# A change to a kernel

A Trainium2 kernel in raw Bass. Each change is traced through the code before it is run; then its result is given, and at the end why.

## The inputs

From the reference program:

~~~python
D_MODEL = 1024
BATCH = 1
SEQ = 512
DEPTH = 1
CHUNK = 64
MIX_WIDTH = D_MODEL
SGU_WIDTH = MIX_WIDTH // 2
SGU_HEADS = 8
SGU_HEAD_DIM = SGU_WIDTH // SGU_HEADS
SGU_BLOCK = 128
RWKV_WIDTH = MIX_WIDTH - SGU_WIDTH
RWKV_HEAD_DIM = 64
RWKV_HEADS = RWKV_WIDTH // RWKV_HEAD_DIM
DECAY_LORA = 64
ICLR_LORA = 64
GATE_LORA = 128
LNX_EPS = 64e-5
IN_WIDTH = 2 * SGU_WIDTH + 3 * RWKV_WIDTH
N_EXPERTS = 32
TOP_K = 4
D_EXPERT = D_MODEL
SWIGLU_ALPHA = 1.702
SWIGLU_LIMIT = 7.0
MOE_BLOCK = 128
RMS_EPS = 1e-5
LN_EPS = 1e-5
kernel_name = "hymba_sgu_rwkv7_moe_block"
_drawn_inputs = setup_inputs
def setup_inputs(seed: int = 0) -> dict:
    key = jax.random.key(seed)
    ks = iter(jax.random.split(key, 40))
    L, D = DEPTH, D_MODEL
    nrm = lambda shape, scale: jax.random.normal(next(ks), shape, jnp.float32) * scale
    gain = lambda shape: 1.0 + nrm(shape, 0.05)
    uni = lambda shape, lo, hi: jax.random.uniform(next(ks), shape, jnp.float32, lo, hi)
    return {
        "x": nrm((BATCH, SEQ, D), 1.0),
        "norm1_g": gain((L, D)),
        "w_in": nrm((L, D, IN_WIDTH), D ** -0.5),
        "sgu_ln_g": gain((L, SGU_WIDTH)),
        "sgu_ln_b": nrm((L, SGU_WIDTH), 0.05),
        "sgu_w": nrm((L, SGU_HEADS, SGU_BLOCK, SGU_BLOCK), SGU_BLOCK ** -0.5),
        "sgu_b": 1.0 + nrm((L, SGU_HEADS, SGU_BLOCK), 0.1),
        "mu_rkv": uni((L, 3, RWKV_WIDTH), 0.0, 1.0),
        "mu_wag": uni((L, 3, D), 0.0, 1.0),
        "decay_w0": uni((L, RWKV_WIDTH), -5.5, 1.0),
        "decay_w1": nrm((L, D, DECAY_LORA), D ** -0.5),
        "decay_w2": nrm((L, DECAY_LORA, RWKV_WIDTH), 0.5 * DECAY_LORA ** -0.5),
        "iclr_a0": nrm((L, RWKV_WIDTH), 0.1),
        "iclr_a1": nrm((L, D, ICLR_LORA), D ** -0.5),
        "iclr_a2": nrm((L, ICLR_LORA, RWKV_WIDTH), ICLR_LORA ** -0.5),
        "gate_g1": nrm((L, D, GATE_LORA), D ** -0.5),
        "gate_g2": nrm((L, GATE_LORA, RWKV_WIDTH), GATE_LORA ** -0.5),
        "k_k": 0.85 + nrm((L, RWKV_WIDTH), 0.05),
        "k_a": gain((L, RWKV_WIDTH)),
        "r_k": nrm((L, RWKV_HEADS, RWKV_HEAD_DIM), 0.1),
        "lnx_g": gain((L, RWKV_WIDTH)),
        "lnx_b": nrm((L, RWKV_WIDTH), 0.05),
        "w_out": nrm((L, MIX_WIDTH, D), MIX_WIDTH ** -0.5),
        "norm2_g": gain((L, D)),
        "router_w": nrm((L, D, N_EXPERTS), D ** -0.5),
        "router_b": nrm((L, N_EXPERTS), 0.01),
        "moe_w1": nrm((L, N_EXPERTS, D, 2 * D_EXPERT), D ** -0.5),
        "moe_b1": nrm((L, N_EXPERTS, 2 * D_EXPERT), 0.01),
        "moe_w2": nrm((L, N_EXPERTS, D_EXPERT, D), D_EXPERT ** -0.5),
        "moe_b2": nrm((L, N_EXPERTS, D), 0.01),
        "final_g": gain((D,)),
    }
def setup_inputs(seed=0):
    import zlib
    import numpy as np
    out = dict(_drawn_inputs(seed))
    spreads = {}
    factors = {'moe_b1': 8.0, 'moe_b2': 8.0}
    for name, (base, spread) in spreads.items():
        noise = np.random.default_rng([zlib.crc32(name.encode()), seed]).standard_normal(out[name].shape)
        drawn = base * np.exp(spread * noise) if base else spread * noise
        out[name] = __import__('jax').numpy.asarray(drawn.astype(out[name].dtype))
    for name, factor in factors.items():
        out[name] = (out[name] * factor).astype(out[name].dtype)
    return out
~~~

## The kernel

This version passes the check below. Parts that the changes do not touch are left out, as marked.

~~~python
from contextlib import ExitStack
import numpy as np
import concourse.bass as bass
from concourse import mybir
ACT = mybir.ActivationFunctionType
ALU = mybir.AluOpType
AX_X = mybir.AxisListType.X
F32 = mybir.dt.float32
F32R = mybir.dt.float32r
I32 = mybir.dt.int32
U32 = mybir.dt.uint32
P = 128
D = 1024
T = 512
NT = T // P
KD = D // P
SG = 512
NF = SG // P
H = 8
HD = 64
C = P
LEVELS = 6
E = 32
TOPK = 4
NOVF = (T * TOPK) // (P + 1)
NB = E + NOVF
NT1 = NB + 1
FE = 2 * D
# ... lines 29 to 31 left out
RMS_EPS = 1e-5
# ... lines 33 to 35 left out
    at, out = 0, {}
# ... lines 37 to 40 left out
CST, NCST = columns(("ident", P), ("tri", 2 * C), ("mask", 4 * C), ("below", P), ("lev1", P),
# ... lines 42 to 74 left out
class Chain:
    def __init__(self, eng, sem, base=0):
        self.eng, self.sem, self.base, self.n = eng, sem, base, 0
    def __call__(self, ins):
        ins.then_inc(self.sem, 1)
        self.n += 1
        self.eng.wait_ge(self.sem, self.base + self.n)
def program(nc, a):
    with ExitStack() as whole:
        sems = {}
        def sem(name):
            if name not in sems:
                sems[name] = whole.enter_context(nc.semaphore(name))
            return sems[name]
        def sb(stack, name, shape, dt=F32):
            return stack.enter_context(nc.sbuf_tensor(name, shape, dt))
        PS = whole.enter_context(nc.psum_tensor("PS", [P, 8, 512], F32))
        ring = sb(whole, "ring", [P, 12, FE])
        cst = sb(whole, "cst", [P, NCST])
# ... lines 94 to 99 stand in the diff
        ident = cst[:, CST["ident"]]
        xn_dram = nc.dram_tensor("xn_rows", [T, D], F32, kind="Internal").ap()
        h_dram = nc.dram_tensor("h_rows", [T, D], F32, kind="Internal").ap()
        y_dram = nc.dram_tensor("y_rows", [NB * P, D], F32, kind="Internal").ap()
        w1_rows = a["moe_w1"].rearrange("l e (k p) f -> l e k p f", p=P)
# ... lines 105 to 116 stand in the diff
    def v(name, n=None, i=0):
        s = VEC[name]
        return vec[:, s] if n is None else vec[:, s.start + n * i:s.start + n * i + n]
    flat = ring[:, :, :].rearrange("p a b -> p (a b)")
# ... lines 121 to 123 left out
    lora_w = flat[:, 20480:22528].rearrange("p (k n) -> p k n", k=KD)
    lora_s = flat[:, 22528:24576].rearrange("p (k n) -> p k n", k=KD)
# ... lines 126 to 133 left out
    at = 0
    am, at = lent(at, H, 4 * C)
    sgt, at = lent(at, SG)
    ar, at = lent(at, NF, 2, C)
    loopb, at = lent(at, 12, SG)
    assert at <= KD * 1536
    at = KD * 1536
    wsT, at = lent(at, H, C)
    ln_rows, at = lent(at, 2, SG)
    bs, at = lent(at, NF * C)
    at = 20480
    uT, at = lent(at, NF, T)
    vN, at = lent(at, NF, SG)
    at = 20480
    anv, at = lent(at, H, 2 * HD)
    pq, at = lent(at, H, 2 * HD)
    tb, at = lent(at, H, C)
    ub, at = lent(at, H, C)
    assert at <= 24576
    x_t = sb(st, "x_t", [P, 2, D])
    hnT = sb(st, "hnT", [P, KD, T + 1])
    yT = hnT[:, :, 0:T]
    pT = [sb(st, f"p{n}T", [P, NF, T + 1]) for n in "rkv"]
    rT, kT, vT = pT
    dT = sb(st, "dT", [P, 2, T])
    icT = sb(st, "icT", [P, NF, T])
# ... lines 160 to 182 stand in the diff
    rstd = small[:, NT:2 * NT]
    bnst = small[:, 16:16 + 6]
    bnag = small[:, 24:24 + 2 * NT]
    vr = small[:, 32:32 + NT]
    omka = small[:, 40:40 + NF]
# ... lines 188 to 194 left out
    x_rows = a["x"].rearrange("b (j p) d -> (b j) p d", p=P)
# ... lines 196 to 198 left out
    def hN(j):
        return kkT[:, :, :].rearrange("p a b -> p (a b)")[:, (j % 2) * D:(j % 2 + 1) * D] if j < 2 else \
            icT[:, :, :].rearrange("p a b -> p (a b)")[:, (j % 2) * D:(j % 2 + 1) * D]
    def xN(j):
        return sgN[:, :, :].rearrange("p a b -> p (a b)")[:, (j % 2) * D:(j % 2 + 1) * D] if j < 2 else \
            rT[:, :, :].rearrange("p a b -> p (a b)")[:, (j % 2) * D:(j % 2 + 1) * D]
# ... lines 205 to 210 stand in the diff
    r_at = {}
    at = 0
# ... lines 213 to 219 stand in the diff
    idxu = gateT[:, 0:NT * 8].bitcast(U32)
# ... lines 221 to 223 left out
    def at(j, first=0):
        return bass.ds(j * C + first, C)
# ... lines 226 to 230 left out
    exw = kT[:, :, :].rearrange("p a b -> p (a b)")[:, D:D + 16 * 2 * E].rearrange("p (i c) -> p i c", i=16)
    def xsq():
        return sgN[:, 0:2, :].rearrange("p a b -> p (a b)")
    def xsq2():
        return dT[:, :, :].rearrange("p a b -> p (a b)")
    block = st.enter_context(nc.Block())
    def f(n):
# ... lines 238 to 247 stand in the diff
        sp.dma_start(lora_g2[:, :], a["gate_g2"][0]).then_inc(sem("lora2_in"), 16)
        for j in range(2, NT):
            sp.wait_ge(sem("xs_done"), j - 1)
            sp.dma_start(x_t[:, j % 2, :], x_rows[j]).then_inc(sem(f"x_in{j % 2}"), 16)
        for k in range(KD):
            sp.dma_start(w_uv[:, k, :], w_in[:, k, 0:2 * SG]).then_inc(sem("w_uv_in"), 16)
# ... lines 254 to 261 stand in the diff
            sp.dma_start(ln_rows[:, i, :], a[name].broadcast_to([P, SG])).then_inc(sem("rows_in"), 16)
        for q in range(2):
            src = a["sgu_b"][0].rearrange("(f q) i -> q f i", q=2)[q].rearrange("(o f) i -> o f i", o=1)
            sp.dma_start(f(bs)[HD * q:HD * q + HD], src.broadcast_to([HD, NF, C])).then_inc(sem("bs_in"), 16)
        sp.wait_ge(sem("sgu_out"), NF)
# ... lines 267 to 277 stand in the diff
        for j in range(2, NT):
            sp.wait_ge(sem("h_done"), j - 1)
            sp.dma_start(x_t[:, j % 2, :], x_rows[j]).then_inc(sem(f"x_in{j % 2}"), 16)
        sp.wait_ge(sem("out_proj"), NT)
        for k in range(6, KD):
            sp.dma_start(ring[:, k, :], w1_rows[0, 0, k]).then_inc(sem(f"w_in{k}"), 16)
        for j in range(NT):
# ... lines 285 to 292 stand in the diff
        zeros(nc.gpsimd.memset(hnT[:, :, 0:1], 0.0))
# ... lines 294 to 297 left out
        zeros(nc.gpsimd.memset(blank[:, :], 0.0))
# ... lines 299 to 307 stand in the diff
        pool.wait_ge(sem("ln_var"), 1)
        nc.gpsimd.tensor_tensor(vr, vr, half[:, 0:NT], ALU.pow).then_inc(sem("ln_rs"), 1)
        pool.wait_ge(sem("ln_rs"), 1)
        pool.wait_ge(sem("kk_ss"), 1)
        nc.gpsimd.tensor_tensor(kkr, kks, half, ALU.pow).then_inc(sem("kk_rs"), 1)
# ... lines 313 to 316 left out
            nc.gpsimd.tensor_copy(sgt, sgN[:, bass.ds(j, 1), :].rearrange("p a b -> p (a b)")).then_inc(sem("sliced"), 1)
            pool.wait_ge(sem("sliced"), j * 3 + 1)
            pool.wait_ge(sem("v_turned"), j) if not first else pool.wait_ge(sem("sgu_moved"), 1)
            pool.sem_inc(sem("wait_only_pool"), 1)
            nc.gpsimd.tensor_copy(f(v_sl[:, :]), vT[:, :, at(j, 1)]).then_inc(sem("sliced"), 1)
            pool.wait_ge(sem("sliced"), j * 3 + 2)
# ... lines 323 to 325 left out
            nc.gpsimd.tensor_copy(gsl[:, :], gateT[:, at(j)]).then_inc(sem("sliced"), 1)
            pool.wait_ge(sem("sliced"), j * 3 + 3)
        def norm(j):
# ... lines 329 to 337 left out
            step(nc.gpsimd.tensor_tensor(y_b, y_b, y3, ALU.add))
            pool.wait_ge(sem("gate_out"), j + 1)
# ... lines 340 to 353 stand in the diff
        for j in range(NT):
# ... lines 355 to 361 left out
        def bank():
# ... lines 363 to 367 left out
        now, before = slice(1, T + 1), slice(0, T)
        pe.wait_ge(sem("lora_mixed"), 2)
# ... lines 370 to 427 left out
            m.then_inc(sem("kk_turned"), 1)
        assert use[0] == N_ACT_USES
        def log_decays(j, first=False):
            pe.wait_ge(sem("sliced"), j * 3 + 1)
# ... lines 432 to 467 left out
            pe.wait_ge(sem("sliced"), j * 3 + 2)
            pe.wait_ge(sem("state_read"), j + 1)
            turn(f(v_sl[:, :]), 4, "v_turned")
            pe.wait_ge(sem("prep"), j * 5 + 1)
            turn(ar[:, :, 0, :], 2)
            pe.wait_ge(sem("prep"), j * 5 + 3)
            pe.wait_ge(sem("exps"), j * 4 + 4)
            turn(f(b_t), 0)
            pe.wait_ge(sem("prep"), j * 5 + 4)
# ... lines 477 to 483 left out
                    pe.wait_ge(sem("y_read"), j + 1)
# ... lines 485 to 505 left out
        def outputs(j, last=False):
# ... lines 507 to 509 left out
                    pe.wait_ge(sem("sliced"), j * 3 + 3)
                    pe.matmul(PS[:, 6, :], gsl[:, :], lora_g2[:, :], start=True, stop=True).then_inc(sem("gate"), 1)
                if l == 4:
                    pe.wait_ge(sem("prep"), j * 5 + 5)
# ... lines 514 to 547 left out
            for h in range(H):
# ... lines 549 to 551 left out
                pe.matmul(yo, am[:, h, C:2 * C], pq[:, h, HD:2 * HD], start=True, stop=False, skip_group_check=True)
                pe.matmul(yo, am[:, h, 3 * C:4 * C], vNt[:, hv], start=False, stop=False, skip_group_check=True)
# ... lines 554 to 563 stand in the diff
        log_decays(0, first=True)
        products(0)
        with pe.Fori(0, NT - 1) as j:
            outputs(j)
# ... lines 568 to 598 stand in the diff
            for i in range(j):
# ... lines 600 to 604 left out
        pe.wait_ge(sem("ovf_b"), 1)
# ... lines 606 to 626 stand in the diff
            u = use[0]
# ... lines 628 to 631 left out
        nc.scalar.activation(ia[HD:P, :], b[HD:P, :], ACT.Copy).then_inc(sem("emptied"), 1)
# ... lines 633 to 646 left out
                act.wait_ge(sem("prep"), j * 5)
# ... lines 648 to 675 left out
        def outputs(j, last=False):
            for l in range(2, LEVELS):
                level(j, l)
                if l == 3:
                    act.wait_ge(sem("gate"), j + 1)
                    nc.scalar.activation(g_sb[:, :], PS[:, 6, :], ACT.Copy).then_inc(sem("gate_out"), 1)
            for i in range(2):
                act.wait_ge(sem("pq"), j * 2 + i + 1)
                nc.scalar.activation(pq[:, 4 * i:4 * i + 4, :].rearrange("p h t -> p (h t)"), PS[:, i, :], ACT.Copy).then_inc(sem("pq_out"), 1)
            if not last:
# ... lines 686 to 694 stand in the diff
            outputs(j)
# ... lines 696 to 711 stand in the diff
    @block.vector
    def _(dve):
        step = Chain(dve, sem("dve_step"))
# ... lines 715 to 721 stand in the diff
        def evac(j):
            dve.wait_ge(sem("xT"), j + 1)
            for q in range(2):
# ... lines 725 to 744 stand in the diff
        def mix(i, n, at):
# ... lines 746 to 754 left out
        nc.vector.tensor_scalar(vr, bnag.rearrange("p (j t) -> p j t", t=2)[:, :, 1], LN_EPS, None, ALU.add).then_inc(sem("ln_var"), 1)
        dve.wait_ge(sem("ln_rs"), 1)
        for j in range(NT):
            step(nc.vector.tensor_scalar(vN[:, j, :], vN[:, j, :], bnag[:, 2 * j:2 * j + 1], vr[:, j:j + 1], ALU.subtract, ALU.mult))
# ... lines 759 to 765 stand in the diff
            nc.vector.tensor_tensor(sq_view(n), kkT[:, n, :], kkT[:, n, :], ALU.mult).then_inc(sem("kk_sq"), 1)
            step(nc.vector.tensor_scalar(dT[:, 1, :], icT[:, n, :], v("k_a", 1, n), omka[:, n:n + 1], ALU.mult, ALU.add))
# ... lines 768 to 782 left out
        for n in range(NF):
            nc.vector.tensor_copy(kkr_wide(n).rearrange("p (j q c) -> p j q c", j=NT, q=2),
                                  kkr4[:, :, n].broadcast_to([P, NT, 2, HD])).then_inc(sem("kk_wide"), 1)
        for n in range(NF):
            mix(2, n, 26)
            dve.wait_ge(sem("kk_turned"), n + 1)
            nc.vector.tensor_tensor(kkT[:, n, :], kkT[:, n, :], PS[:, 6, :], ALU.mult).then_inc(sem("kk_scaled"), 1)
        dve.wait_ge(sem("filled"), N_ACT_USES)
        nc.vector.tensor_copy(yT[:, 0:NF, :], uT).then_inc(sem("sgu_moved"), 1)
# ... lines 792 to 798 stand in the diff
# ... lines 799 to 801 left out
        def prepare(j):
            step = Chain(dve, sem("dve_prep"), j)
            dve.wait_ge(sem("exps"), j * 4 + 1)
            nc.vector.scalar_tensor_tensor(ar[:, :, 0, :], kkT[:, :, at(j)], -1.0, f(e_ex), ALU.mult, ALU.mult).then_inc(sem("prep"), 1)
            dve.wait_ge(sem("exps"), j * 4 + 2)
            nc.vector.tensor_tensor(ar[:, :, 1, :], rT[:, :, at(j, 1)], f(e_in), ALU.mult).then_inc(sem("prep"), 1)
            step(nc.vector.tensor_tensor(f(b_t), kkT[:, :, at(j)], icT[:, :, at(j)], ALU.mult))
            dve.wait_ge(sem("exps"), j * 4 + 3)
            nc.vector.tensor_tensor(b_t, b_t, e_inv, ALU.mult).then_inc(sem("prep"), 1)
            nc.vector.tensor_tensor(f(k_t), kT[:, :, at(j, 1)], f(e_inv), ALU.mult).then_inc(sem("prep"), 1)
            nc.vector.tensor_tensor(f(rk_t), rT[:, :, at(j, 1)], kT[:, :, at(j, 1)], ALU.mult).then_inc(sem("prep"), 1)
# ... lines 813 to 845 left out
        def outputs(j, last=False):
# ... lines 847 to 864 left out
            for q in range(2):
                ins = nc.vector.tensor_tensor(halves(y_b, HD)[:, q], y_half(q).rearrange("p (n d) -> p n d", n=NF),
                                              halves(mean, 1)[:, q].broadcast_to([P, NF, HD]), ALU.subtract)
                step(ins) if q == 0 else ins.then_inc(sem("y_read"), 1)
# ... lines 869 to 873 left out
            nc.vector.tensor_scalar(var, var, 1.0 / HD, LNX_EPS, ALU.mult, ALU.add).then_inc(sem("lnx_var"), 1)
# ... lines 875 to 878 left out
        with dve.Fori(0, NT - 1) as j:
# ... lines 880 to 907 stand in the diff
            step(nc.vector.max_index(jk(idxu, 8)[:, j, :], top[:, j, :], logit[:, j, :]))
# ... lines 909 to 911 left out
        nc.vector.tensor_tensor(top[:, :, 0:TOPK], top[:, :, 0:TOPK],
                                t4[:, 0:NT].rearrange("p (j o) -> p j o", o=1).broadcast_to([P, NT, TOPK]), ALU.subtract).then_inc(sem("gate_in"), 1)
# ... lines 914 to 923 left out
        step(nc.vector.tensor_reduce(r_at["sm"], g16, AX_X, ALU.add))
        step(nc.vector.reciprocal(r_at["sr"], r_at["sm"]))
        step(nc.vector.tensor_tensor(g16, g16, r_at["sr"].rearrange("p (j o) -> p j o", o=1).broadcast_to([P, NT, TOPK]), ALU.mult))
# ... lines 927 to 938 left out
        rk, q, q2, blk, ov = (r_at[n] for n in ("rk", "q", "q2", "blk", "ov"))
# ... lines 940 to 956 left out
        step(nc.vector.tensor_copy(slot_of[:, :], ov))
# ... lines 958 to 972 stand in the diff
# ... lines 973 to 979 left out
        step(nc.vector.tensor_scalar(nb[:, 0:1], ovs[0:1, E:E + 1], float(E - 1), None, ALU.add))
# ... lines 981 to 987 stand in the diff
    w_hi = sb(st, "w_hi", [P, HL, FE], F32R)
    w_lo = sb(st, "w_lo", [P, HL, FE], F32R)
    x_hi = sb(st, "x_hi", [P, D], F32R)
# ... lines 991 to 997 stand in the diff
    glu = sb(st, "glu", [P, D])
    sig = sb(st, "sig", [P, D])
# ... lines 1000 to 1015 stand in the diff
    def load_count(eng, less=0):
# ... lines 1017 to 1025 stand in the diff
        def load_w2(e, before):
            for c in range(KD, CH):
                sp.wait_ge(sem("split"), before * CH + c + 1)
                k = 2 * (c - KD)
                sp.dma_start(ring[:, c, :].rearrange("p (k f) -> p k f", k=2),
                             w2_rows[0, one(e), :, k:k + 2, :].rearrange("o p k f -> (o p) k f")).then_inc(sem(f"w_in{c}"), 16)
        with sp.Fori(0, n1) as i0:
            i, before = i0 + 1, i0
# ... lines 1034 to 1048 left out
    def _(pool):
# ... lines 1050 to 1062 left out
            pool.wait_ge(sem("sig"), i + 1)
# ... lines 1064 to 1077 left out
        with pool.Fori(0, n2) as i1:
# ... lines 1079 to 1081 left out
            gather(i + 1)
# ... lines 1083 to 1102 stand in the diff
        def turn(src, done):
# ... lines 1104 to 1158 left out
        turn_a(n1)
# ... lines 1160 to 1168 stand in the diff
            cc = c - KD if last else c
# ... lines 1170 to 1173 left out
            nc.scalar.activation(w_hi[:, cc % HL, :], ring[:, c, :], ACT.Copy).then_inc(sem("high"), 5 if first_end else 1)
# ... lines 1175 to 1181 left out
            act.wait_ge(sem("glu"), i + 1)
            nc.scalar.activation(sig[:, :], glu[:, :], ACT.Sigmoid, scale=ALPHA).then_inc(sem("sig"), 1)
# ... lines 1184 to 1191 left out
        def step(i, i_1):
            high(0, i)
            sigmoid(i_1)
            high(1, i)
            if not isinstance(i, int):
                out_rows(i1, i1 * CH + 2 * CH)
            for c in range(2, 7):
                high(c, i)
            a_high(i_1)
            for c in range(7, 11):
                high(c, i)
            x_high(i + 1)
            high(11, i)
# ... lines 1205 to 1213 left out
        for j in range(NT):
            act.wait_ge(sem("summed"), TOPK * (j + 1))
            if j:
                act.wait_ge(sem("final_sq"), j)
# ... lines 1218 to 1230 stand in the diff
            nc.vector.tensor_scalar(dst[:, :], ones, sel_of_block[:, one(i)], None, ALU.mult)
# ... lines 1232 to 1249 left out
            nc.vector.tensor_scalar(glu[:, :], pairs[:, :, 0], LIMIT, None, ALU.min).then_inc(sem("glu"), 1)
# ... lines 1251 to 1266 left out
        a_low(n1)
# ... lines 1268 to 1285 stand in the diff
    import concourse.bacc as bacc
    from concourse.bass_utils import run_bass_kernel_spmd
    i = {k: np.asarray(v) for k, v in inputs.items()}
    cst, lev = constants()
# ... lines 1290 to 1305 left out
~~~

## The check

Each version is built for the chip and then run in the instruction-level simulator with its race detector on. The run must end, and the outputs must be finite and agree with the reference within bounds. A version can fail by a data race, a semaphore race, a deadlock, NaN or inf, wrong values, a read of memory that it has not written, or a refusal by the build. The simulator fills memory that was never written with NaN and refuses most reads of bytes that still belong to an earlier tile. The race detector takes semaphore waits and drains, with what follows from them, as order. Queue order serves between TensorE's matmuls and transposes, except in the row-tile case below; on another engine it does not order a compute instruction's write after an earlier compute instruction's read, whatever the distance. It also counts as data races, when nothing orders them, two engines on one PSUM bank and 32-partition quadrant, reads included; two matmuls from different row tiles of one tiling mode into one bank and quadrant; and two Pool instructions in which different Q7 cores both read or both write the same 16 partitions, the cores being counted from each operand's start partition. A wait on an engine's compute instruction covers its earlier compute instructions. Most reads of SBUF or PSUM bytes last written under another tensor's name are refused, padding included.

## Change 1, to the kernel above

~~~diff
--- before.py
+++ after.py
@@ -94,6 +94,7 @@
         tok_of_row = sb(whole, "tok_of_row", [P, NT1], I32)
         slot_of = sb(whole, "slot_of", [P, NT * TOPK], I32)
         gate_of = sb(whole, "gate_of", [P, NT * TOPK])
+        bias = sb(whole, "bias", [2 * E, FE + D], F32R)
         sel_of_block = sb(whole, "sel_of_block", [2 * E, NT1])
         expert_of_block = sb(whole, "expert_of_block", [1, NT1], I32)
         n_blocks = sb(whole, "n_blocks", [1, 2], I32)
@@ -105,12 +106,12 @@
         w2_rows = a["moe_w2"].rearrange("l e (k p) f -> l e p k f", p=P)
         with ExitStack() as st:
             first_half(nc, st, a, sem, sb, PS, ring, cst, tok_of_row, slot_of, gate_of,
-                       sel_of_block, expert_of_block, n_blocks, xn_dram, h_dram, y_dram, w1_rows)
+                       sel_of_block, expert_of_block, n_blocks, bias, xn_dram, h_dram, y_dram, w1_rows)
         with ExitStack() as st:
             experts(nc, st, a, sem, sb, PS, ring, cst, tok_of_row, slot_of, gate_of,
-                    sel_of_block, expert_of_block, n_blocks, xn_dram, h_dram, y_dram, w1_rows, w2_rows)
+                    sel_of_block, expert_of_block, n_blocks, bias, xn_dram, h_dram, y_dram, w1_rows, w2_rows)
 def first_half(nc, st, a, sem, sb, PS, ring, cst, tok_of_row, slot_of, gate_of,
-               sel_of_block, expert_of_block, n_blocks, xn_dram, h_dram, y_dram, w1_rows):
+               sel_of_block, expert_of_block, n_blocks, bias, xn_dram, h_dram, y_dram, w1_rows):
     ident = cst[:, CST["ident"]]
     ones = cst[:, CST["ones"]]
     vec = sb(st, "vec", [P, NVEC])
@@ -160,23 +161,24 @@
     kkT = sb(st, "kkT", [P, NF, T])
     sgN = sb(st, "sgN", [P, NT, SG])
     gateT = sb(st, "gateT", [P, T])
-    tw = sb(st, "tw", [HD + 1, T])
+    tw_ = sb(st, "tw", [P, T])
+    tw = tw_[0:HD + 1, :]
     ia = sb(st, "ia", [P, T])
-    lora_w2 = sb(st, "lora_w2", [HD + 1, SG])
+    lora_w2_ = sb(st, "lora_w2", [P, SG])
+    lora_w2 = lora_w2_[0:HD + 1, :]
     lora_a2 = sb(st, "lora_a2", [P, SG])
     lora_g2 = sb(st, "lora_g2", [P, SG])
     lev = sb(st, "lev", [P, LEVELS * HD], I32)
-    small = sb(st, "small", [P, 256])
+    small = sb(st, "small", [P, 160])
     headrk = sb(st, "headrk", [P, NF * H])
-    rows = sb(st, "rows", [P, 2, SG])
+    rows = x_t[:, 1, :].rearrange("p (a b) -> p a b", a=2)
     (e_in, e_ex, e_inv, b_t, k_t, rk_t, bN, kN, vNt, z_b, gT, y_b) = (loopb[:, i, :] for i in range(12))
     sT = sb(st, "sT", [P, NF * HD])
-    s0 = sb(st, "s0", [P, NF * HD])
-    fT = sb(st, "fT", [P, NF * HD])
-    blank = sb(st, "blank", [P, 256])
-    gsl = sb(st, "gsl", [P, P])
-    v_sl = sb(st, "v_sl", [P, NF * C])
-    g_sb = sb(st, "g_sb", [P, SG])
+    blank = sb(st, "blank", [P, P])
+    s0, fT = lora_w2_[:, 0:NF * HD], lora_w2_[:, NF * HD:2 * NF * HD]
+    gsl = tw_[:, 0:P]
+    v_sl = lora_a2
+    g_sb = ia
     y2 = dT[:, 0, :]
     y3 = dT[:, 1, :]
     ss = small[:, 0:NT]
@@ -205,6 +207,7 @@
     norm2 = kT[:, :, :].rearrange("p a b -> p (a b)")[:, 0:D]
     router_w = vT[:, :, :].rearrange("p a b -> p (a b)")[:, 0:KD * E].rearrange("p (k e) -> p k e", k=KD)
     router_b = vT[:, :, :].rearrange("p a b -> p (a b)")[:, 256:256 + E]
+    bias_raw = flat[0:2 * E, 20480:20480 + FE + D]
     xnT = vT[:, :, :].rearrange("p a b -> p (a b)")[:, 512:512 + D].rearrange("p (k t) -> p k t", k=KD)
     route = hnT[:, :, :].rearrange("p a b -> p (a b)")
     roh = x_t[:, :, :].rearrange("p a b -> p (a b)").rearrange("p (i r) -> p i r", i=16)
@@ -213,7 +216,7 @@
     for name, n in (("logit", NT * E), ("top", NT * 8), ("idxf", NT * TOPK), ("oh", NT * TOPK * E),
                     ("m", NT * E), ("rank", NT * E), ("cntT", 8), ("ovfB", P), ("ovs", E + 1),
                     ("tmp", NT * TOPK * E), ("rk", 16), ("q", 16), ("q2", 16), ("blk", 16), ("ov", 16),
-                    ("e0", 16), ("boh", 16 * NT1), ("ex", 16), ("sm", 4), ("sr", 4)):
+                    ("e0", 16), ("boh", 16 * NT1), ("boh_tok", 16 * NT1), ("ex", 16), ("sm", 4), ("sr", 4)):
         r_at[name] = route[:, at:at + n]
         at += n
     assert at <= KD * (T + 1)
@@ -238,10 +241,10 @@
         return n.rearrange("p (f c) -> p f c", f=NF)
     @block.sync
     def _(sp):
-        sp.dma_start(cst[:, :], a["cst"]).then_inc(sem("cst_in"), 16)
+        sp.dma_start(vec[:, :], a["vec"]).then_inc(sem("vec_in"), 16)
         for j in range(2):
             sp.dma_start(x_t[:, j, :], x_rows[j]).then_inc(sem(f"x_in{j}"), 16)
-        sp.dma_start(vec[:, :], a["vec"]).then_inc(sem("vec_in"), 16)
+        sp.dma_start(cst[:, :], a["cst"]).then_inc(sem("cst_in"), 16)
         sp.dma_start(lora_w, a["lora_1"].rearrange("(k p) n -> p k n", p=P)).then_inc(sem("lora_in"), 16)
         sp.dma_start(lora_w2[:, :], a["lora_w2"]).then_inc(sem("lora2_in"), 16)
         sp.dma_start(lora_a2[HD:P, :], a["iclr_a2"][0]).then_inc(sem("lora2_in"), 16)
@@ -254,8 +257,6 @@
         for k in range(KD):
             sp.dma_start(w_rkv[:, k, :], w_in[:, k, 2 * SG:5 * SG]).then_inc(sem("w_rkv_in"), 16)
         sp.dma_start(lev[:, :], a["lev"]).then_inc(sem("lev_in"), 16)
-        for i, name in enumerate(("lnx_g", "lnx_b")):
-            sp.dma_start(rows[:, i, :], a[name].broadcast_to([P, SG])).then_inc(sem("lnx_in"), 16)
         sp.wait_ge(sem("filled"), 10 + 2 * NF)
         sp.dma_start(wsT, a["sgu_wT"]).then_inc(sem("ws_in"), 16)
         for i, name in enumerate(("sgu_ln_g", "sgu_ln_b")):
@@ -267,11 +268,18 @@
         sp.dma_start(w_out, w_out_d).then_inc(sem("w_out_in"), 16)
         sp.wait_ge(sem("zeros"), 7)
         for b in range(E, NB):
-            sp.dma_start(y_dram[b * P:(b + 1) * P, :].rearrange("p (a c) -> p a c", c=256),
-                         blank[:, :].rearrange("p (o c) -> p o c", o=1).broadcast_to([P, D // 256, 256])).then_inc(sem("blanked"), 16)
-        for j in range(2):
-            sp.wait_ge(sem("kk_turned"), NF)
-            sp.dma_start(x_t[:, j, :], x_rows[j]).then_inc(sem(f"x_in{j}"), 16)
+            sp.dma_start(y_dram[b * P:(b + 1) * P, :].rearrange("p (a c) -> p a c", c=P),
+                         blank[:, :].rearrange("p (o c) -> p o c", o=1).broadcast_to([P, D // P, P])).then_inc(sem("rows_out"), 16)
+        sp.wait_ge(sem("kk_turned"), NF)
+        for i, name in enumerate(("lnx_g", "lnx_b")):
+            sp.dma_start(rows[:, i, :], a[name].broadcast_to([P, SG])).then_inc(sem("lnx_in"), 16)
+        sp.dma_start(x_t[:, 0, :], x_rows[0]).then_inc(sem("x_in0"), 16)
+        sp.wait_ge(sem("y"), NT)
+        for q in range(2):
+            sp.dma_start(bias_raw[q * E:(q + 1) * E, 0:FE], a["moe_b1"][0]).then_inc(sem("bias_in"), 16)
+            sp.dma_start(bias_raw[q * E:(q + 1) * E, FE:FE + D], a["moe_b2"][0]).then_inc(sem("bias_in"), 16)
+        sp.wait_ge(sem("y_gated"), NT)
+        sp.dma_start(x_t[:, 1, :], x_rows[1]).then_inc(sem("x_in1"), 16)
         sp.wait_ge(sem("y_out"), NT)
         for k in range(6):
             sp.dma_start(ring[:, k, :], w1_rows[0, 0, k]).then_inc(sem(f"w_in{k}"), 16)
@@ -285,8 +293,7 @@
             sp.wait_ge(sem("xn_done"), j + 1)
             sp.dma_start(h_dram[j * P:(j + 1) * P, :], hN(j)).then_inc(sem("rows_out"), 16)
             sp.dma_start(xn_dram[j * P:(j + 1) * P, :], xN(j)).then_inc(sem("rows_out"), 16)
-        sp.wait_ge(sem("rows_out"), 16 * 2 * NT)
-        sp.wait_ge(sem("blanked"), 16 * NOVF)
+        sp.wait_ge(sem("rows_out"), 16 * (2 * NT + NOVF))
     @block.gpsimd
     def _(pool):
         zeros = Chain(pool, sem("zeros"))
@@ -299,9 +306,9 @@
         pool.wait_ge(sem("cst_in"), 16)
         half = cst[:, CST["half"]]
         for j in range(NT):
-            pool.wait_ge(sem("ms1"), j + 1)
-            nc.gpsimd.tensor_tensor(rstd[:, j:j + 1], ss[:, j:j + 1], half[:, 0:1], ALU.pow).then_inc(sem("rstd1"), 1)
-            pool.wait_ge(sem("rstd1"), j + 1)
+            pool.wait_ge(sem("ms"), j + 1)
+            nc.gpsimd.tensor_tensor(rstd[:, j:j + 1], ss[:, j:j + 1], half[:, 0:1], ALU.pow).then_inc(sem("rstd"), 1)
+            pool.wait_ge(sem("rstd"), j + 1)
         pool.wait_ge(sem("ws_in"), 16)
         nc.gpsimd.memset(wsT[HD:P, :, 0:HD], 0.0).then_inc(sem("ws_masked"), 1)
         pool.wait_ge(sem("ws_masked"), 1)
@@ -340,14 +347,15 @@
             nc.gpsimd.tensor_tensor(y_b, y_b, g_sb[:, :], ALU.mult).then_inc(sem("y_gated"), 1)
             pool.wait_ge(sem("y_gated"), j + 1)
         slices(0, first=True)
+        pool.wait_ge(sem("lnx_in"), 32)
         with pool.Fori(0, NT - 1) as j:
             slices(j + 1)
             norm(j)
         norm(NT - 1)
         for j in range(NT):
-            pool.wait_ge(sem("ms2"), j + 1)
-            nc.gpsimd.tensor_tensor(rstd[:, j:j + 1], ss[:, j:j + 1], half[:, 0:1], ALU.pow).then_inc(sem("rstd2"), 1)
-            pool.wait_ge(sem("rstd2"), j + 1)
+            pool.wait_ge(sem("ms"), NT + j + 1)
+            nc.gpsimd.tensor_tensor(rstd[:, j:j + 1], ss[:, j:j + 1], half[:, 0:1], ALU.pow).then_inc(sem("rstd"), 1)
+            pool.wait_ge(sem("rstd"), NT + j + 1)
     @block.tensor
     def _(pe):
         pe.wait_ge(sem("cst_in"), 16)
@@ -554,10 +562,10 @@
                 m = pe.matmul(yo, f(gT)[p0:p0 + HD, n, :], s0[p0:p0 + HD, n * HD:(n + 1) * HD],
                               start=False, stop=True, skip_group_check=True)
             m.then_inc(sem("y"), 1)
-        def turn_y(j):
+        def turn_y(j, bank=1):
             pe.wait_ge(sem("y_gated"), j + 1)
             for n in range(NF):
-                m = nc.tensor.transpose(PS[:, 1, n * P:(n + 1) * P], y_b[:, n * P:(n + 1) * P], ident)
+                m = nc.tensor.transpose(PS[:, bank, n * P:(n + 1) * P], y_b[:, n * P:(n + 1) * P], ident)
             m.then_inc(sem("y_turned"), 1)
         pe.wait_ge(sem("sgu_moved"), 1)
         pe.wait_ge(sem("emptied"), N_ACT_USES)
@@ -568,31 +576,47 @@
             products(j + 1)
             turn_y(j)
         outputs(NT - 1, last=True)
-        turn_y(NT - 1)
-        pe.wait_ge(sem("w_out_in"), 16)
-        pe.wait_ge(sem("y_out"), NT)
-        for j in range(NT):
+        def project_out(j):
             b = 2 * (j % 2)
+            if j == 1:
+                pe.wait_ge(sem("y_read"), NT + 1)
             if j >= 2:
                 pe.wait_ge(sem("h_done"), j - 1)
+            if j == NT - 1:
+                pe.wait_ge(sem("y_out"), NT)
             for n in range(2):
                 for k in range(KD):
                     m = pe.matmul(PS[:, b + n, :], yT[:, k, j * P:(j + 1) * P], w_out[:, k, n * 512:(n + 1) * 512],
                                   start=(k == 0), stop=(k == KD - 1))
             m.then_inc(sem("out_proj"), 1)
-        pe.wait_ge(sem("router_in"), 32)
-        for j in range(NT):
+        def turn_xn(j):
             pe.wait_ge(sem("xn_done"), j + 1)
             if j:
                 pe.wait_ge(sem("xnT_out"), j)
             for k in range(KD):
                 m = nc.tensor.transpose(PS[:, 4 + k // 4, (k % 4) * P:(k % 4 + 1) * P], xN(j)[:, k * P:(k + 1) * P], ident)
             m.then_inc(sem("xn_turned"), 1)
+        def logits(j):
             pe.wait_ge(sem("xnT_out"), j + 1)
             for k in range(KD):
-                m = pe.matmul(PS[:, 6, j * E:(j + 1) * E], xnT[:, k, :], router_w[:, k, :],
+                m = pe.matmul(PS[:, 7, j * E:(j + 1) * E], xnT[:, k, :], router_w[:, k, :],
                               start=(k == 0), stop=(k == KD - 1))
             m.then_inc(sem("logits"), 1)
+        pe.wait_ge(sem("w_out_in"), 16)
+        pe.wait_ge(sem("y_out"), NT - 1)
+        project_out(0)
+        turn_y(NT - 1, bank=6)
+        project_out(1)
+        turn_xn(0)
+        project_out(2)
+        pe.wait_ge(sem("router_in"), 32)
+        logits(0)
+        turn_xn(1)
+        project_out(3)
+        logits(1)
+        for j in range(2, NT):
+            turn_xn(j)
+            logits(j)
         pe.wait_ge(sem("mask_m"), 1)
         mm = r_at["m"].rearrange("p (j e) -> p j e", j=NT)
         for j in range(NT):
@@ -606,21 +630,21 @@
         pe.matmul(PS[:, 2, 0:E + 1], r_at["ovfB"][0:E, :], cst[0:E, CST["over"]], start=True, stop=True).then_inc(sem("ovf_sum"), 1)
         pe.wait_ge(sem("onehots"), 1)
         boh = r_at["boh"].rearrange("p (i b) -> p i b", i=16)
-        ex = r_at["ex"]
+        boh_tok = r_at["boh_tok"].rearrange("p (i b) -> p i b", i=16)
         for i in range(16):
-            m = pe.matmul(PS[:, 3, 0:NT1], roh[:, i, :], boh[:, i, :], start=(i == 0), stop=(i == 15))
+            m = pe.matmul(PS[:, 3, 0:NT1], roh[:, i, :], boh_tok[:, i, :], start=(i == 0), stop=(i == 15))
         m.then_inc(sem("tok_table"), 1)
         pe.wait_ge(sem("exw"), 1)
         for i in range(16):
-            m = pe.matmul(PS[0:2 * E, 4, 0:NT1], exw[:, i, :], boh[:, i, :], start=(i == 0), stop=(i == 15))
+            m = pe.matmul(PS[0:2 * E, 4, E:NT1], exw[:, i, :], boh[:, i, E:NT1], start=(i == 0), stop=(i == 15))
         m.then_inc(sem("exp_table"), 1)
     @block.scalar
     def _(act):
         for j in range(NT):
             act.wait_ge(sem(f"x_in{j % 2}"), 16 * (j // 2 + 1))
             if j:
-                act.wait_ge(sem("sumsq1"), j)
-            nc.scalar.activation(xsq(), x_t[:, j % 2, :], ACT.Square, accum_out=ss[:, j:j + 1]).then_inc(sem("sumsq1"), 1)
+                act.wait_ge(sem("sumsq"), j)
+            nc.scalar.activation(xsq(), x_t[:, j % 2, :], ACT.Square, accum_out=ss[:, j:j + 1]).then_inc(sem("sumsq"), 1)
         use = [0]
         def filled():
             act.wait_ge(sem("filled"), use[0] + 1)
@@ -686,9 +710,9 @@
                 exps(j + 1)
             act.wait_ge(sem("y_read"), j + 2)
             nc.scalar.activation(y2, y_b, ACT.Square).then_inc(sem("y_squared"), 1)
-        def y_out(j):
+        def y_out(j, bank=1):
             act.wait_ge(sem("y_turned"), j + 1)
-            nc.scalar.activation(yT[:, NF:2 * NF, at(j)], f(PS[:, 1, :]), ACT.Copy).then_inc(sem("y_out"), 1)
+            nc.scalar.activation(yT[:, NF:2 * NF, at(j)], f(PS[:, bank, :]), ACT.Copy).then_inc(sem("y_out"), 1)
         exps(0, first=True)
         products(0)
         with act.Fori(0, NT - 1) as j:
@@ -696,16 +720,20 @@
             products(j + 1)
             y_out(j)
         outputs(NT - 1, last=True)
-        y_out(NT - 1)
-        act.wait_ge(sem("y_out"), NT)
+        act.wait_ge(sem("prep"), 5 * NT)
+        act.wait_ge(sem("sliced"), 3 * NT)
         act.dma_start(norm2, a["norm2_g"].broadcast_to([P, D])).then_inc(sem("norm2_in"), 16)
         act.dma_start(router_w, a["router_w"].rearrange("l (k p) e -> (l p) k e", p=P)).then_inc(sem("router_in"), 16)
         act.dma_start(router_b, a["router_b"].broadcast_to([P, E])).then_inc(sem("router_in"), 16)
+        y_out(NT - 1, bank=6)
+        act.wait_ge(sem("bias_one"), 1)
+        nc.scalar.activation(bias[:, :], bias_raw, ACT.Copy).then_inc(sem("bias_hi"), 1)
+        act.wait_ge(sem("y_out"), NT)
         for j in range(NT):
             act.wait_ge(sem("h_done"), j + 1)
             if j:
-                act.wait_ge(sem("sumsq2"), j)
-            nc.scalar.activation(xsq2(), hN(j), ACT.Square, accum_out=ss[:, j:j + 1]).then_inc(sem("sumsq2"), 1)
+                act.wait_ge(sem("sumsq"), NT + j)
+            nc.scalar.activation(xsq2(), hN(j), ACT.Square, accum_out=ss[:, j:j + 1]).then_inc(sem("sumsq"), 1)
         act.wait_ge(sem("gate_in"), 1)
         top = r_at["top"].rearrange("p (j t) -> p j t", j=NT)
         nc.scalar.activation(gate_of[:, :].rearrange("p (j k) -> p j k", j=NT), top[:, :, 0:TOPK], ACT.Exp).then_inc(sem("gate_exp"), 1)
@@ -715,7 +743,7 @@
         dve.wait_ge(sem("cst_in"), 16)
         dve.wait_ge(sem("vec_in"), 16)
         def scale(j):
-            dve.wait_ge(sem("rstd1"), j + 1)
+            dve.wait_ge(sem("rstd"), j + 1)
             if j >= 2:
                 dve.wait_ge(sem("xT"), j - 1)
             nc.vector.tensor_scalar(xs_view(j), x_t[:, j % 2, :], rstd[:, j:j + 1], None, ALU.mult).then_inc(sem("xs_done"), 1)
@@ -725,20 +753,23 @@
                 g = v("norm1")[:, 4 * q:4 * q + 4].rearrange("p (k o) -> p k o", o=1).broadcast_to([P, 4, P])
                 nc.vector.tensor_tensor(hnT[:, 4 * q:4 * q + 4, 1 + j * P:1 + (j + 1) * P],
                                         PS[:, 2 * j + q, :].rearrange("p (k t) -> p k t", k=4), g, ALU.mult).then_inc(sem("hn_done"), 1)
-        for j in range(NT):
-            dve.wait_ge(sem("sumsq1"), j + 1)
-            nc.vector.tensor_scalar(ss[:, j:j + 1], ss[:, j:j + 1], 1.0 / D, RMS_EPS, ALU.mult, ALU.add).then_inc(sem("ms1"), 1)
+        def mix_lora():
+            dve.wait_ge(sem("lora_in"), 16)
+            mw = v("mu_wag").rearrange("p (i k o) -> p i k o", i=3, o=1)
+            for i, (lo, n) in enumerate(((0, HD), (HD, HD), (P, P))):
+                step(nc.vector.tensor_tensor(lora_s[:, :, lo:lo + n], lora_w[:, :, lo:lo + n],
+                                             mw[:, i].broadcast_to([P, KD, n]), ALU.mult))
+            nc.vector.tensor_tensor(lora_w, lora_w, lora_s, ALU.subtract).then_inc(sem("lora_mixed"), 2)
+        for j in range(NT):
+            dve.wait_ge(sem("sumsq"), j + 1)
+            nc.vector.tensor_scalar(ss[:, j:j + 1], ss[:, j:j + 1], 1.0 / D, RMS_EPS, ALU.mult, ALU.add).then_inc(sem("ms"), 1)
             scale(j)
+            if j == 1:
+                mix_lora()
             if j:
                 evac(j - 1)
-        dve.wait_ge(sem("lora_in"), 16)
-        mw = v("mu_wag").rearrange("p (i k o) -> p i k o", i=3, o=1)
-        for i, (lo, n) in enumerate(((0, HD), (HD, HD), (P, P))):
-            step(nc.vector.tensor_tensor(lora_s[:, :, lo:lo + n], lora_w[:, :, lo:lo + n],
-                                         mw[:, i].broadcast_to([P, KD, n]), ALU.mult))
-        nc.vector.tensor_tensor(lora_w, lora_w, lora_s, ALU.subtract).then_inc(sem("lora_mixed"), 2)
         evac(NT - 1)
-        nc.vector.tensor_scalar(omka, v("k_a"), -1.0, 1.0, ALU.mult, ALU.add).then_inc(sem("omka"), 1)
+        step(nc.vector.tensor_scalar(omka, v("k_a"), -1.0, 1.0, ALU.mult, ALU.add))
         for n in range(NF):
             step(nc.vector.tensor_scalar(headrk[:, n * H:(n + 1) * H], cst[:, CST["head"]][:, n * H:(n + 1) * H],
                                          v("r_k", 1, n), None, ALU.mult))
@@ -759,7 +790,6 @@
             step(nc.vector.tensor_tensor(vN[:, j, :], vN[:, j, :], ln_rows[:, 0, :], ALU.mult))
             nc.vector.tensor_tensor(vN[:, j, :], vN[:, j, :], ln_rows[:, 1, :], ALU.add).then_inc(sem("ln_done"), 1)
         dve.wait_ge(sem("zeros"), 7)
-        dve.wait_ge(sem("omka"), 1)
         for n in range(NF):
             mix(1, n, 18)
             step(nc.vector.tensor_scalar(kkT[:, n, :], kT[:, n, 1:T + 1], v("k_k", 1, n), None, ALU.mult))
@@ -792,7 +822,7 @@
         dve.wait_ge(sem("sgu_moved"), 1)
         dve.wait_ge(sem("sgu_out"), NF)
         dve.wait_ge(sem("lev_in"), 16)
-        dve.wait_ge(sem("lnx_in"), 32)
+        before = step.n
         for free in ("state_read", "bonus_read", "y_read"):
             dve.sem_inc(sem(free), 1)
         hd = lambda t: t.rearrange("p (h d) -> p h d", h=H)
@@ -880,28 +910,44 @@
             outputs(j)
             products(j + 1)
         outputs(NT - 1, last=True)
-        step = Chain(dve, sem("dve_step2"))
-        dve.wait_ge(sem("y_out"), NT)
-        dve.wait_ge(sem("norm2_in"), 16)
-        for j in range(NT):
+        step = Chain(dve, sem("dve_step"), before)
+        def norm2_rows(j):
             b = 2 * (j % 2)
             dve.wait_ge(sem("out_proj"), j + 1)
             dve.wait_ge(sem(f"x_in{j % 2}"), 16 * (j // 2 + 1 + 2))
             nc.vector.tensor_tensor(hN(j), PS[:, b:b + 2, :].rearrange("p a b -> p (a b)"), x_t[:, j % 2, :], ALU.add).then_inc(sem("h_done"), 1)
-            dve.wait_ge(sem("sumsq2"), j + 1)
-            nc.vector.tensor_scalar(ss[:, j:j + 1], ss[:, j:j + 1], 1.0 / D, RMS_EPS, ALU.mult, ALU.add).then_inc(sem("ms2"), 1)
-            dve.wait_ge(sem("rstd2"), j + 1)
+            dve.wait_ge(sem("sumsq"), NT + j + 1)
+            nc.vector.tensor_scalar(ss[:, j:j + 1], ss[:, j:j + 1], 1.0 / D, RMS_EPS, ALU.mult, ALU.add).then_inc(sem("ms"), 1)
+            dve.wait_ge(sem("rstd"), NT + j + 1)
             nc.vector.scalar_tensor_tensor(xN(j), hN(j), rstd[:, j:j + 1], norm2, ALU.mult, ALU.mult).then_inc(sem("xn_done"), 1)
-        for j in range(NT):
+        def xn_out(j):
             dve.wait_ge(sem("xn_turned"), j + 1)
             if j:
                 dve.wait_ge(sem("logits"), j)
             nc.vector.tensor_copy(xnT.rearrange("p k t -> p (k t)"), PS[:, 4:6, :].rearrange("p a b -> p (a b)")).then_inc(sem("xnT_out"), 1)
+        linear = bias_raw[:, 0:FE].rearrange("p (f t) -> p f t", t=2)[:, :, 1]
+        dve.wait_ge(sem("bias_in"), 64)
+        nc.vector.tensor_scalar(linear, linear, 1.0, None, ALU.add).then_inc(sem("bias_one"), 1)
+        dve.wait_ge(sem("prep"), 5 * NT)
+        dve.wait_ge(sem("sliced"), 3 * NT)
+        dve.wait_ge(sem("norm2_in"), 16)
+        norm2_rows(0)
+        dve.wait_ge(sem("bias_hi"), 1)
+        low_half = slice(E, 2 * E)
+        dve.wait_ge(sem("bias_one"), 1)
+        nc.vector.tensor_tensor(bias[low_half, :], bias_raw[low_half, :], bias[low_half, :].bitcast(F32), ALU.subtract).then_inc(sem("bias_lo"), 1)
+        norm2_rows(1)
+        xn_out(0)
+        norm2_rows(2)
+        xn_out(1)
+        norm2_rows(3)
+        xn_out(2)
+        xn_out(3)
         jk = lambda t, n: t.rearrange("p (j e) -> p j e", j=NT)
         logit, top, idxf = jk(r_at["logit"], E), jk(r_at["top"], 8), r_at["idxf"]
         dve.wait_ge(sem("logits"), NT)
         dve.wait_ge(sem("router_in"), 32)
-        step(nc.vector.tensor_tensor(logit, jk(PS[:, 6, 0:NT * E], E),
+        step(nc.vector.tensor_tensor(logit, jk(PS[:, 7, 0:NT * E], E),
                                      router_b.rearrange("p (o e) -> p o e", o=1).broadcast_to([P, NT, E]), ALU.add))
         for j in range(NT):
             step(nc.vector.max(top[:, j, :], logit[:, j, :]))
@@ -958,15 +1004,14 @@
         boh = r_at["boh"].rearrange("p (i b) -> p i b", i=16)
         step(nc.vector.tensor_tensor(boh, blk.rearrange("p (i o) -> p i o", o=1).broadcast_to([P, 16, NT1]),
                                      cst[:, CST["iota_b"]].rearrange("p (o b) -> p o b", o=1).broadcast_to([P, 16, NT1]), ALU.is_equal))
-        for i in range(16):
-            s = cst[:, CST["tok"]]
-            ins = nc.vector.tensor_scalar(roh[:, i, :], cst[:, CST["iota_r"]], rk[:, i:i + 1],
-                                          s[:, i // TOPK:i // TOPK + 1], ALU.is_equal, ALU.mult)
-            step(ins)
+        step(nc.vector.tensor_tensor(roh, rk.rearrange("p (i o) -> p i o", o=1).broadcast_to([P, 16, P]),
+                                     cst[:, CST["iota_r"]].rearrange("p (o r) -> p o r", o=1).broadcast_to([P, 16, P]), ALU.is_equal))
+        boh_tok = r_at["boh_tok"].rearrange("p (j k b) -> p j (k b)", j=NT, k=TOPK)
+        step(nc.vector.tensor_tensor(boh_tok, r_at["boh"].rearrange("p (j c) -> p j c", j=NT),
+                                     cst[:, CST["tok"]].rearrange("p (j o) -> p j o", o=1).broadcast_to([P, NT, TOPK * NT1]), ALU.mult))
         dve.sem_inc(sem("onehots"), 1)
         step(nc.vector.scalar_tensor_tensor(r_at["ex"], rk, 0.0, idxf, ALU.is_equal, ALU.mult))
-        step(nc.vector.tensor_copy(exw,
-                                   r_at["ex"].rearrange("p (i o) -> p i o", o=1).broadcast_to([P, 16, 2 * E])))
+        step(nc.vector.tensor_copy(exw, r_at["ex"].rearrange("p (i o) -> p i o", o=1).broadcast_to([P, 16, 2 * E])))
         dve.sem_inc(sem("exw"), 1)
         dve.wait_ge(sem("tok_table"), 1)
         step(nc.vector.tensor_copy(tok_of_row[:, :], PS[:, 3, 0:NT1]))
@@ -981,7 +1026,7 @@
         step(nc.vector.tensor_scalar(nb[:, 1:2], ovs[0:1, E:E + 1], float(E - 2), None, ALU.add))
         step(nc.vector.tensor_copy(n_blocks[:, :], nb))
 def experts(nc, st, a, sem, sb, PS, ring, cst, tok_of_row, slot_of, gate_of,
-            sel_of_block, expert_of_block, n_blocks, xn_dram, h_dram, y_dram, w1_rows, w2_rows):
+            sel_of_block, expert_of_block, n_blocks, bias, xn_dram, h_dram, y_dram, w1_rows, w2_rows):
     ident = cst[:, CST["ident"]]
     HL = 3
     CH = 12
@@ -991,7 +1036,6 @@
     x_lo = sb(st, "x_lo", [P, D], F32R)
     a_hi = sb(st, "a_hi", [P, D], F32R)
     a_lo = sb(st, "a_lo", [P, D], F32R)
-    bias = sb(st, "bias", [2 * E, FE + D], F32R)
     pick_up = sb(st, "pick_up", [2 * E, P], F32R)
     pick_down = sb(st, "pick_down", [2 * E, P], F32R)
     x_rows = sb(st, "x_rows", [P, D])
@@ -1000,16 +1044,14 @@
     hid = sb(st, "hid", [P, D])
     y_out = sb(st, "y_out", [P, D])
     index = sb(st, "index", [P, 1], I32)
-    idx4 = sb(st, "idx4", [P, 4], I32)
     stat = sb(st, "stat", [P, 16])
     flat = ring[:, :, :].rearrange("p a b -> p (a b)")
-    bias_raw = flat[0:2 * E, 8 * FE:8 * FE + FE + D]
     h_rows = [flat[:, j * D:(j + 1) * D] for j in range(NT)]
     final_g = flat[:, NT * D:(NT + 1) * D]
     hidP = PS[:, 0:4, :].rearrange("p a b -> p (a b)")
     turnP = PS[:, 4:6, :].rearrange("p a b -> p (a b)")
     outP = PS[:, 6:8, :].rearrange("p a b -> p (a b)")
-    picked_rows = (x_rows, glu, sig, hid)
+    picked_rows = [flat[:, (6 + q) * D:(7 + q) * D] for q in range(4)] + [t[:, :] for t in (x_rows, glu, sig, hid)]
     def one(i):
         return slice(i, i + 1) if isinstance(i, int) else bass.ds(i, 1)
     block = st.enter_context(nc.Block())
@@ -1017,9 +1059,6 @@
         return eng.value_load(n_blocks[0:1, less:less + 1], min_val=E - 1 - less, max_val=NB - 1 - less)
     @block.sync
     def _(sp):
-        for q in range(2):
-            sp.dma_start(bias_raw[q * E:(q + 1) * E, 0:FE], a["moe_b1"][0]).then_inc(sem("bias_in"), 16)
-            sp.dma_start(bias_raw[q * E:(q + 1) * E, FE:FE + D], a["moe_b2"][0]).then_inc(sem("bias_in"), 16)
         n1 = load_count(sp)
         def expert(i):
             return sp.value_load(expert_of_block[0:1, one(i)], min_val=0, max_val=E - 1)
@@ -1083,20 +1122,20 @@
             gate(i)
         store(n2)
         store(n1)
-        for j in range(NT + 1):
-            for k in range(TOPK if j < NT else 0):
-                q = j * TOPK + k
-                if q >= 4:
-                    pool.wait_ge(sem("summed"), q - 3)
-                idx = idx4[:, q % 4:q % 4 + 1]
-                nc.gpsimd.tensor_copy(idx, slot_of[:, q:q + 1]).then_inc(sem("index4"), 1)
-                pool.wait_ge(sem("index4"), q + 1)
-                nc.gpsimd.indirect_dma_start(picked_rows[q % 4][:, :], None, y_dram,
-                                             bass.IndirectOffsetOnAxis(idx, 0)).then_inc(sem(f"row_in{q % 4}"), 16)
-            if j:
-                pool.wait_ge(sem("final_ms"), j)
-                nc.gpsimd.tensor_tensor(stat[:, 7 + j:8 + j], stat[:, j - 1:j], cst[:, CST["half"]][:, 0:1], ALU.pow).then_inc(sem("final_rs"), 1)
-                pool.wait_ge(sem("final_rs"), j)
+        def last_scale(j):
+            pool.wait_ge(sem("final_ms"), j + 1)
+            nc.gpsimd.tensor_tensor(stat[:, 8 + j:9 + j], stat[:, j:j + 1], cst[:, CST["half"]][:, 0:1], ALU.pow).then_inc(sem("final_rs"), 1)
+            pool.wait_ge(sem("final_rs"), j + 1)
+        for q in range(NT * TOPK):
+            if q == 12:
+                last_scale(0)
+            place = q % len(picked_rows)
+            if q >= len(picked_rows):
+                pool.wait_ge(sem("summed"), q - len(picked_rows) + 1)
+            nc.gpsimd.indirect_dma_start(picked_rows[place], None, y_dram,
+                                         bass.IndirectOffsetOnAxis(slot_of[:, q:q + 1], 0)).then_inc(sem(f"row_in{place}"), 16)
+        for j in range(1, NT):
+            last_scale(j)
     @block.tensor
     def _(pe):
         n1 = load_count(pe)
@@ -1160,9 +1199,6 @@
         down(n1, last=True)
     @block.scalar
     def _(act):
-        act.wait_ge(sem("bias_in"), 64)
-        act.wait_ge(sem("bias_one"), 1)
-        nc.scalar.activation(bias[:, :], bias_raw, ACT.Copy).then_inc(sem("bias_hi"), 1)
         n1, n2 = load_count(act), load_count(act, 1)
         act.sem_inc(sem("y_ready"), 1)
         def high(c, i, last=False):
@@ -1218,13 +1254,6 @@
             nc.scalar.activation(y_out[:, :], h_rows[j], ACT.Square, accum_out=stat[:, j:j + 1]).then_inc(sem("final_sq"), 1)
     @block.vector
     def _(dve):
-        linear = bias_raw[:, 0:FE].rearrange("p (f t) -> p f t", t=2)[:, :, 1]
-        dve.wait_ge(sem("bias_in"), 64)
-        nc.vector.tensor_scalar(linear, linear, 1.0, None, ALU.add).then_inc(sem("bias_one"), 1)
-        dve.wait_ge(sem("bias_hi"), 1)
-        low_half = slice(E, 2 * E)
-        dve.wait_ge(sem("bias_one"), 1)
-        nc.vector.tensor_tensor(bias[low_half, :], bias_raw[low_half, :], bias[low_half, :].bitcast(F32), ALU.subtract).then_inc(sem("bias_lo"), 1)
         n1 = load_count(dve)
         ones = cst[0:2 * E, CST["ones"]]
         def pick(dst, i):
@@ -1268,18 +1297,23 @@
         for c in range(KD, CH):
             low(c, n1 + 1, last=True)
         dve.wait_ge(sem("h_in"), 16 * (NT + 1))
-        for j in range(NT):
-            for k in range(TOPK):
-                q = j * TOPK + k
-                dve.wait_ge(sem(f"row_in{q % 4}"), 16 * (q // 4 + 1))
-                if k:
-                    dve.wait_ge(sem("summed"), q)
-                nc.vector.scalar_tensor_tensor(h_rows[j], picked_rows[q % 4][:, :], gate_of[:, q:q + 1], h_rows[j],
-                                               ALU.mult, ALU.add).then_inc(sem("summed"), 1)
+        def last_norm(j):
             dve.wait_ge(sem("final_sq"), j + 1)
             nc.vector.tensor_scalar(stat[:, j:j + 1], stat[:, j:j + 1], 1.0 / D, RMS_EPS, ALU.mult, ALU.add).then_inc(sem("final_ms"), 1)
             dve.wait_ge(sem("final_rs"), j + 1)
             nc.vector.scalar_tensor_tensor(h_rows[j], h_rows[j], stat[:, 8 + j:9 + j], final_g, ALU.mult, ALU.mult).then_inc(sem("out_done"), 1)
+        for j in range(NT):
+            for k in range(TOPK):
+                q = j * TOPK + k
+                place = q % len(picked_rows)
+                dve.wait_ge(sem(f"row_in{place}"), 16 * (q // len(picked_rows) + 1))
+                if k:
+                    dve.wait_ge(sem("summed"), q)
+                nc.vector.scalar_tensor_tensor(h_rows[j], picked_rows[place], gate_of[:, q:q + 1], h_rows[j],
+                                               ALU.mult, ALU.add).then_inc(sem("summed"), 1)
+                if k == 2 and j:
+                    last_norm(j - 1)
+        last_norm(NT - 1)
 def features(x):
     return np.ascontiguousarray(x.reshape(-1, P).T)
 def kernel(**inputs):
~~~

### Trace

1. The diff in order.
- `bias` moves to the whole scope. `tw`, `lora_w2` widen to P rows.
- `s0`, `fT`, `gsl`, `v_sl`, `g_sb`, `rows` become views of `lora_w2_`, `tw_`, `lora_a2`, `ia`, `x_t[:, 1]`. `small` and `blank` shrink.
- `bias_raw` goes to ring floats 20480..23551; `boh_tok` is added to `route`.
- SP: cst/vec swap, later `lnx_in`, bias loads, `rows_out` for blank rows.
- `ms`, `rstd`, `sumsq` merge two phases each.
- PE: `turn_y(3)` in bank 6, interleaved `project_out`, `turn_xn`, `logits` (bank 7), `boh_tok`, narrower exp table.
- ACT: earlier norm2/router DMAs, bias rounding.
- DVE: earlier `mix_lora`, reused `dve_step`, interleaved norm2, whole-tensor one-hots.
- Experts: eight gather places, offsets straight from `slot_of`, delayed `last_norm`.

2. Space. Removed in bytes per partition: rows 4096, s0 1024, fT 1024, blank 512, gsl 512, v_sl 2048, g_sb 2048, small 384, total 11648. Added: bias 12288. The growth is 640. `NCST` and `NVEC` are not printed, so the full total cannot be formed. Hidden lines 188 to 194 decide whether 160 columns hold `small`; nothing printed exceeds column 44.

3. Aliases: can a loop write hit an earlier reader? `v_sl` is written by Pool after `sgu_moved` ≥ 1, and DVE signals that after `filled` reaches `N_ACT_USES`, behind the lora matmuls. `gsl` follows on Pool. `g_sb` is written after `gate`, a PE signal later than those matmuls. The first writers of `s0` and `fT` are left out; the printed `y` read of `s0` has legal partitions and width 64.

4. `rows` in `x_t[:, 1]`. SP loads it after `kk_turned` ≥ 4, the old guard of the x reload. Pool waits `lnx_in` ≥ 32 before any `norm`. The x row 1 reload waits `y_gated` ≥ 4, which covers Pool's earlier reads. `x_in1` counts 16, 32, 48, 64; `norm2_rows(1)` wants 16*(0+1+2)=48 and `norm2_rows(3)` wants 64. `x_in0` does likewise. Matches.

5. `bias_raw` covers anv, pq and tb, rows 0..63. SP waits `y` ≥ 4, after the last PE reads of pq and the solves that fed it. DVE adds 1 after `bias_in` ≥ 64, ACT rounds after `bias_one`, DVE subtracts rows 32..63 after `bias_hi`. Both DVE SBUF inputs start at partition 32, so the quadrant hang in the Trainium skill's VectorE page does not arise. SP loads chunks 0..5 and 6..7 only, ending at float 16383; no overlap. The bias bytes have the same tensor name in both halves.

6. Early norm2/router loads overwrite kT and vT. ACT waits `prep` ≥ 20 and `sliced` ≥ 12. `prepare` makes five increments per trip, the last after reading rT and kT; the v slice is `sliced` 3j+2. DVE takes the same waits before writing kkT, sgN, icT and rT, so its write-after-read is ordered.

7. PSUM in `project_out`. Trip 0 writes banks 0 and 1 after `y_out` ≥ 3, so ACT's bank 1 read for j=2 is complete. The last pq copies also read banks 0 and 1; their PE-side wait is left out, yet the y matmuls consume pq. Could DVE still read y in 0 or 1? `products` turns b_t into bank 0 before its `y_read` wait, which argues against bank 0. Bank 1's full user list is not printed. Trip 1 writes banks 2 and 3 after `y_read` ≥ 5, exactly 1+4. Trips 2 and 3 wait `h_done` 1 and 2. Bank 6 was read by ACT for `gate_out`, and `y_gated` follows through Pool. Bank 7 is written only after `xnT_out`, behind DVE and, through `sumsq`, ACT.

8. yT: trip 0 reads columns 0..127 while ACT may write 384..511. Disjoint. Trip 3 waits `y_out` ≥ 4.

9. Deadlock by hand. PE: out 0, turn_y 3, out 1, turn_xn 0, out 2, logits 0, turn_xn 1, out 3, logits 1. DVE: bias_one, norm 0, bias_lo, norm 1, xn_out 0, norm 2, xn_out 1, norm 3. ACT reaches sumsq 5 after `y_out(3)` and bias_hi, needing turn_y 3 and bias_one only. Out 2 needs `h_done` 1; logits 0 needs xn_out 0, after norm 1, which needs out 1. xn_out 1 needs turn_xn 1 and logits 1 (count). Norm 3 needs out 3, already free by `h_done` 2. The tail alternates turn_xn 2, xn_out 2, logits 2, turn_xn 3, xn_out 3. No cycle.

10. Merged counts: `ms`, `rstd`, `sumsq` reach 4, then 5..8, and waits use NT+j+1, but for ACT's own on `sumsq`, which uses NT+j. `rows_out` ends at 16*(8+15)=368. `dve_step` resumes at `before`; prepare uses its own chain. The step object used inside `outputs` is left out, so that point stays with the hidden lines.

11. `mix_lora` at j=1. The old code already mixed before `evac(3)`, while PE might read xs of trip 3; that alternates with trip 1. `lora_in` is queued before any SP wait. No cycle, and `omka` is now a step.

12. Routing. NT1=48. Route sum: 128+32+16+512+128+128+8+128+33+512+80+16+768+768+16+4+4=3281, under 4104. The token factor moves from roh to boh_tok with j=i//4; the product per i is unchanged. Both steps complete before `onehots`. The x_t overwrite follows `sumsq` 8, behind every `h_done`.

13. Exp table columns 0..31 are no longer written. The table's reader, lines 973 to 979, is left out and unchanged. `w1_rows[0, 0, k]` is hard-wired for block 0, consistent with first blocks being experts in order without the table. No printed line reads those columns.

14. Gathers. Ring places use floats 6144..10239; h and final_g end at 5119. These w1 chunks were split before the end of the last up-projection, which `store(n1)` follows. Place p waits `summed` q-7 for q ≥ 8, and `row_in` wants 32 on its second use. `last_scale(0)` at q=12 waits `final_ms` 1, given after q=6, already issued. `last_norm(1)` follows q=10; Pool meanwhile needs `summed` ≤ 8 to issue 12..15, then scales. No cycle. Offset columns have the same [P, 1] form as idx4.

15. Forecast: no printed line yields a fault. The riskiest new access is `project_out(0)` in banks 0 and 1, where ACT's bank 1 read for j=2 is ordered by `y_out` ≥ NT-1. The remaining risks are hidden readers: table columns 0..31, `s0`'s first use, and the space total. A pass is expected.

Verdict before the run: it passes the check (chance of passing: 75 in 100).

### Result

The version passed the check.

## Why change 1 passed

A near version deadlocked:

~~~text
DeadlockException: Deadlock detected!
simulate(): machine quiescent with 6 timeline(s) still parked — deadlock:
  Core 0: DVE waits for PL, PL waits for DVE.
  The program has branches, so an instruction said to be still to come may never run.
  Core 0: DVE is stuck at I-3974 (TensorScalarPtr, kernel.py:1300): final_rs (Sem243) is 0 and must be >= 1. PL I-3117 (TensorTensor, kernel.py:1133) would add 1, but comes 2 instructions after I-3114, where PL is stuck; 3 more instructions would add to it.
[cut]
~~~

From that version to this one:

~~~diff
--- before.py
+++ after.py
@@ -1123,5 +1123,11 @@
         store(n2)
         store(n1)
+        def last_scale(j):
+            pool.wait_ge(sem("final_ms"), j + 1)
+            nc.gpsimd.tensor_tensor(stat[:, 8 + j:9 + j], stat[:, j:j + 1], cst[:, CST["half"]][:, 0:1], ALU.pow).then_inc(sem("final_rs"), 1)
+            pool.wait_ge(sem("final_rs"), j + 1)
         for q in range(NT * TOPK):
+            if q == 12:
+                last_scale(0)
             place = q % len(picked_rows)
             if q >= len(picked_rows):
@@ -1129,8 +1135,6 @@
             nc.gpsimd.indirect_dma_start(picked_rows[place], None, y_dram,
                                          bass.IndirectOffsetOnAxis(slot_of[:, q:q + 1], 0)).then_inc(sem(f"row_in{place}"), 16)
-        for j in range(NT):
-            pool.wait_ge(sem("final_ms"), j + 1)
-            nc.gpsimd.tensor_tensor(stat[:, 8 + j:9 + j], stat[:, j:j + 1], cst[:, CST["half"]][:, 0:1], ALU.pow).then_inc(sem("final_rs"), 1)
-            pool.wait_ge(sem("final_rs"), j + 1)
+        for j in range(1, NT):
+            last_scale(j)
     @block.tensor
     def _(pe):
~~~

The change gives Pool eight gather places and delays DVE's `last_norm(j - 1)` until `k == 2` of the next row tile. The first delayed norm comes after q=6, with `summed` at 7, and waits for `final_rs` ≥ 1.

In the near version Pool issues all sixteen gathers before any `final_rs` increment. Gather q needs `summed` ≥ q-7. Gather 14 gets its 7, but gather 15 needs 8. The eighth increment is DVE's q=7, which follows `last_norm(0)`. The message shows DVE stuck at `final_rs` 0, with Pool's first increment still ahead of where Pool is parked. I-3114 is likely gather 15 or its wait. The "3 more instructions" fit the other three scales.

The passing version keeps this right with `if q == 12: last_scale(0)`. Gather 11 needs `summed` 4. `final_ms` 1 needs `final_sq` 1 and DVE's q=6, whose gather is already issued. Pool then raises `final_rs`, and gathers 12..15 need 5..8. The next norm follows q=10, at `summed` 11, so nothing blocks gather 15.

The rule comes from the code's own wait counts; the message confirms the cycle.

On a chip. No chip run of this version is shown, and a pass in the simulator leaves that open.

The trace in hindsight. The decisive step is 14: it traced "`last_scale(0)` at q=12", found `final_ms` 1 already reachable and found `summed` ≤ 8 enough for the last gathers. It did not say that gather 15 is the one that closes the cycle if the scale comes later.

Step 9 is false in "needing turn_y 3 and bias_one only": ACT also waits `prep` ≥ 20, `sliced` ≥ 12 and `h_done` ≥ 1 before sumsq 5. No cycle follows, since DVE signals `h_done` before it waits on that sumsq.

Steps 2, 3, 7, 10 and 13 rested partly on left-out lines. The pass settles, for the build and simulator, the space, `s0`'s first write, bank 1's users, the chain inside `outputs` and the unwritten table columns.

To carry over. When a consumer's wait is moved into a loop that also frees ring places, compute the free count at that wait and check that the producer reaches the matching increment without needing a later free.
